# A change to a kernel

A Trainium2 kernel in raw Bass. Each change is traced through the code before it is run; then its result is given, and at the end why.

## The inputs

From the reference program:

~~~python
D_MODEL = 1024
BATCH = 1
SEQ = 256
DEPTH = 2
DEC_BATCH = 8
DEC_SEQ = 1
PAST_LEN = 1024
PAGE_SIZE = 128
N_A_LAYERS = DEPTH // 2
N_B_LAYERS = DEPTH - N_A_LAYERS
CHUNK = 128
D_SGU = 2 * D_MODEL
SGU_GROUPS = 8
SGU_GROUP_DIM = D_SGU // SGU_GROUPS
N_HEADS = 16
QK_NOPE_DIM = 128
QK_ROPE_DIM = 64
V_HEAD_DIM = 128
Q_LORA_RANK = 384
KV_LORA_RANK = 256
ROPE_THETA = 10000.0
D_FF = -(-8 * D_MODEL // (3 * 256)) * 256
ATTN_SCALE = (QK_NOPE_DIM + QK_ROPE_DIM) ** -0.5
EPS = 1e-6
Q_BLOCK = 128
kernel_name = "yoco_chunk_sgu_mla_decoder_step"
_drawn_inputs = setup_inputs
def setup_inputs(seed: int = 0) -> dict:
    key = jax.random.key(seed)
    ks = jax.random.split(key, 26)
    f32 = jnp.float32
    def w(k, shape, fan_in):
        return jax.random.normal(k, shape, f32) * fan_in ** -0.5
    def gain(k, shape):
        return 1.0 + 0.05 * jax.random.normal(k, shape, f32)
    n_pages = PAST_LEN // PAGE_SIZE
    n_used = DEC_BATCH * n_pages
    n_phys = n_used + max(1, n_used // 4)
    perm = jax.random.permutation(ks[3], n_phys)[:n_used]
    page_table = perm.reshape(DEC_BATCH, n_pages).astype(jnp.int32)
    return {
        "x_prompt": jax.random.normal(ks[0], (BATCH, SEQ, D_MODEL), f32),
        "x_sample": jax.random.normal(ks[1], (DEC_BATCH, DEC_SEQ, D_MODEL), f32),
        "cache_kv_latent": jax.random.normal(ks[2], (n_phys, PAGE_SIZE, KV_LORA_RANK), f32),
        "cache_k_rope": jax.random.normal(ks[4], (n_phys, PAGE_SIZE, QK_ROPE_DIM), f32),
        "page_table": page_table,
        "norm_mix": gain(ks[5], (DEPTH, D_MODEL)),
        "sgu_w_in": w(ks[6], (N_A_LAYERS, D_MODEL, 2 * D_SGU), D_MODEL),
        "sgu_v_norm": gain(ks[7], (N_A_LAYERS, D_SGU)),
        "sgu_w_s": 0.5 * w(ks[8], (N_A_LAYERS, SGU_GROUPS, CHUNK, CHUNK), CHUNK),
        "sgu_b_s": 1.0 + 0.1 * jax.random.normal(ks[9], (N_A_LAYERS, SGU_GROUPS, CHUNK), f32),
        "sgu_w_out": w(ks[10], (N_A_LAYERS, D_SGU, D_MODEL), D_SGU),
        "norm_ffn": gain(ks[11], (DEPTH, D_MODEL)),
        "ffn_w_in": w(ks[12], (DEPTH, D_MODEL, 2 * D_FF), D_MODEL),
        "ffn_w_out": w(ks[13], (DEPTH, D_FF, D_MODEL), D_FF),
        "kv_norm": gain(ks[14], (D_MODEL,)),
        "w_dkv": w(ks[15], (D_MODEL, KV_LORA_RANK + QK_ROPE_DIM), D_MODEL),
        "kv_latent_norm": gain(ks[16], (KV_LORA_RANK,)),
        "w_uk": w(ks[17], (KV_LORA_RANK, N_HEADS, QK_NOPE_DIM), KV_LORA_RANK),
        "w_uv": w(ks[18], (KV_LORA_RANK, N_HEADS, V_HEAD_DIM), KV_LORA_RANK),
        "w_dq": w(ks[19], (N_B_LAYERS, D_MODEL, Q_LORA_RANK), D_MODEL),
        "q_norm": gain(ks[20], (N_B_LAYERS, Q_LORA_RANK)),
        "w_uq": w(ks[21], (N_B_LAYERS, Q_LORA_RANK, N_HEADS * (QK_NOPE_DIM + QK_ROPE_DIM)), Q_LORA_RANK),
        "w_o": w(ks[22], (N_B_LAYERS, N_HEADS * V_HEAD_DIM, D_MODEL), N_HEADS * V_HEAD_DIM),
        "final_norm": gain(ks[23], (D_MODEL,)),
    }
def setup_inputs(seed=0):
    import zlib
    import numpy as np
    out = dict(_drawn_inputs(seed))
    spreads = {}
    factors = {'q_norm': 8.0}
    for name, (base, spread) in spreads.items():
        noise = np.random.default_rng([zlib.crc32(name.encode()), seed]).standard_normal(out[name].shape)
        drawn = base * np.exp(spread * noise) if base else spread * noise
        out[name] = __import__('jax').numpy.asarray(drawn.astype(out[name].dtype))
    for name, factor in factors.items():
        out[name] = (out[name] * factor).astype(out[name].dtype)
    return out
~~~

## The kernel

This version passes the check below. Parts that the changes do not touch are left out, as marked.

~~~python
from contextlib import ExitStack
import numpy as np
import concourse.bass as bass
from concourse import mybir
F32 = mybir.dt.float32
F32R = mybir.dt.float32r
I32 = mybir.dt.int32
ACT = mybir.ActivationFunctionType
ALU = mybir.AluOpType
AX = mybir.AxisListType.X
P = 128
D = 1024
NP_, NS = 256, 8
T = NP_ + NS
KD = D // P
# ... lines 16 to 20 left out
H = 16
PAIRS = H // 2
LAT, ROPE, NOPE = 256, 64, 128
KL = LAT // P
QR = 384
KQ = QR // P
# ... lines 27 to 35 left out
BLK = 8
SLAB = BLK * P
RING = 4
AHEAD = 3
BANKS = 4
FO = 3
X2_AT = 24736
# ... lines 43 to 49 stand in the diff
    _n += _chunks
SLABS = _s
NORMS = [("mix0", D, KD), ("v", DS, KS), ("ffn0", D, KD), ("mix1", D, KD), ("q", QR, KQ), ("lat", LAT, KL),
         ("ffn1", D, KD), ("final", D, KD)]
NQ = {name: q for q, (name, _, _) in enumerate(NORMS)}
ACC0 = [sum(n for _, _, n in NORMS[:q]) for q in range(len(NORMS))]
SQ0 = [sum(n for _, _, n in NORMS[:q]) for q in range(len(NORMS))]
STEPS = 2
def wait(eng, sem, c, i=0, k=0):
    if isinstance(i, int):
        if c + k * i > 0:
            eng.wait_ge(sem, c + k * i)
    else:
        eng.wait_ge(sem, i * k + c if k else c)
def build(nc, xT, w_stream, w_uv, gains, v_gain, lat_gain, q_gain, wsT, ws00_in, bs, cosT, sinT, w_ukT, pages, table,
          y_out, c_out, kr_out, v_out):
    with ExitStack() as ctx:
        def sb(name, shape, dt=F32, c=ctx):
            return c.enter_context(nc.sbuf_tensor(name, shape, dt))
        def sem(name):
            return ctx.enter_context(nc.semaphore(name))
        ps = ctx.enter_context(nc.psum_tensor("ps", [P, 8, 512], F32))
# ... lines 72 to 80 left out
        Ra, Rc, yr, total, cosb, sinb = (work[:, x, :] for x in range(6))
        sq = sb("sq", [P, 2, T])
        tt = sb("tt", [P, 3, T])
# ... lines 84 to 88 left out
        gl = sb("gl", [P, KL, 1])
# ... lines 90 to 127 left out
        ohi = sb("ohi", [P, H, T], F32R)
        olo = sb("olo", [P, H, T], F32R)
        qrhi = sb("qrhi", [P, PAIRS, T], F32R)
        qrlo = sb("qrlo", [P, PAIRS, T], F32R)
        cT = sb("cT", [P, KL, T])
        kr = sb("kr", [P, T])
        cThi = sb("cThi", [P, KL, NP_], F32R)
        cTlo = sb("cTlo", [P, KL, NP_], F32R)
        krzhi = sb("krzhi", [P, 2, NP_], F32R)
        krzlo = sb("krzlo", [P, 2, NP_], F32R)
        pg = sb("pg", [P, BUFS, PAGES, PAGE])
        qsl = sb("qsl", [P, KL, NS, H])
        qsr = sb("qsr", [P, 2, NS, H])
        qns = sb("qns", [P, H, NS])
        swap = work[:, 6, 0:P]
# ... lines 143 to 148 left out
        cqhi, vhi, pthi, khi = parts(xhi[:])
        cqlo, vlo, ptlo, klo = parts(xlo[:])
        acc = ps[:, 5, 0:T]
        Rq = tt[:, 2, :]
        pr = tt[:].rearrange("p a t -> p (a t)")[:, 0:6 * P].rearrange("p (e k) -> p e k", e=2)
# ... lines 154 to 157 left out
        qlt = flat[:, 0:4 * LAT].rearrange("p (a c) -> p a c", a=4)
        qrs = flat[:, 7 * T:7 * T + PAIRS * NS].rearrange("p (a s) -> p a s", a=PAIRS)
# ... lines 160 to 179 left out
        raw_ready = [sem(f"raw_ready{r}") for r in range(RING)]
        raw_first, hi_first, lo_first, xg_done = map(sem, ("raw_first", "hi_first", "lo_first", "xg_done"))
        h_in = [sem(f"h_in{q}") for q in range(KD // 2)]
        gains_in, sgu_in, rope_in, uk_in, uv_in, tab_in = map(
            sem, ("gains_in", "sgu_in", "rope_in", "uk_in", "uv_in", "tab_in"))
        pages_ready = [sem(f"pages_ready{r}") for r in range(BUFS)]
        v_saved, ckr_saved, y_saved = map(sem, ("v_saved", "ckr_saved", "y_saved"))
        const_done, wsm_done = map(sem, ("const_done", "wsm_done"))
        hi_ready, lo_ready, slab_used = map(sem, ("hi_ready", "lo_ready", "slab_used"))
        psum_read = sem("psum_read")
        sq_done, acc_done, sum_done, root_done, norm_step, rms_ready = map(
            sem, ("sq_done", "acc_done", "sum_done", "root_done", "norm_step", "rms_ready"))
        xhi_done, xlo_done = map(sem, ("xhi_done", "xlo_done"))
        gelu_done, wshi_done, wslo_done, vsr_done, vs_done, vt_done, vthi_done, vtlo_done = map(
            sem, ("gelu_done", "wshi_done", "wslo_done", "vsr_done", "vs_done", "vt_done", "vthi_done", "vtlo_done"))
        mix_done, mixr_done, mbs_done, gt_done, ghi_done, glo_done = map(
# ... lines 196 to 208 stand in the diff
        k_done, khi_done, klo_done, vhi_done, vlo_done = map(
            sem, ("k_done", "khi_done", "klo_done", "vhi_done", "vlo_done"))
        sc_done, max_done, nm_done, exp_done, ri_done, pn_done, pt_done, pthi_done, ptlo_done = map(
            sem, ("sc_done", "max_done", "nm_done", "exp_done", "ri_done", "pn_done", "pt_done", "pthi_done", "ptlo_done"))
        pv_done, ohi_done, olo_done = map(sem, ("pv_done", "ohi_done", "olo_done"))
        ssc_done, snm_done, sexp_done, spt_done, ptc_done, spv_done, os_done = map(
            sem, ("ssc_done", "snm_done", "sexp_done", "spt_done", "ptc_done", "spv_done", "os_done"))
        new_done, nst_done, nsn_done, cns_done, wz_done, mn_done, dd_done, ww_done, sum_step, wt_done = map(
            sem, ("new_done", "nst_done", "nsn_done", "cns_done", "wz_done", "mn_done", "dd_done", "ww_done",
                  "sum_step", "wt_done"))
        wnd_done, wtt_done, selw_done, ol_done, olc_done, olt_done, ols_done, uvs_done, ov_done, ovt_done, ohis_done, olos_done = map(
            sem, ("wnd_done", "wtt_done", "selw_done", "ol_done", "olc_done", "olt_done", "ols_done", "uvs_done", "ov_done", "ovt_done",
                  "ohis_done", "olos_done"))
        y_done, hg_done = map(sem, ("y_done", "hg_done"))
        XB = (6, 7, 4)
        X0 = {"mix0": 0, "ffn0": KD, "mix1": 2 * KD, "ffn1": 4 * KD}
        QA_S, QA_N = STAGES["qa"]
        PR_S = STAGES["pr"][0]
        WO_S = STAGES["wo"][0]
        MID = (0, 2, 3, 4, 6, 7, None, None)
        END = (1, None, None, 5, None, None, None, None)
        JOIN = 5
        def wait_query(e, x):
            if (KQ * x + KQ - 1) % BLK == BLK - 1:
                e.wait_ge(slab_used, QA_S + (KQ * x + KQ) // BLK)
            else:
# ... lines 235 to 240 stand in the diff
        @block.sync
        def _(sp):
            xk = xT.rearrange("(k p) t -> p k t", p=P)
            def load(c, i=0, k=0):
                wait(sp, lo_ready, c - RING + 1, i, k)
# ... lines 246 to 258 left out
            sp.dma_start(cosb[:], cosT).then_inc(rope_in, 16)
            sp.dma_start(sinb[:], sinT).then_inc(rope_in, 16)
            sp.dma_start(gl[:].rearrange("p k o -> p (k o)"), lat_gain).then_inc(rope_in, 16)
            sp.dma_start(gq[:].rearrange("p k o -> p (k o)"), q_gain).then_inc(rope_in, 16)
            sp.dma_start(tab[:], table).then_inc(tab_in, 16)
# ... lines 264 to 280 left out
            sp.wait_ge(slab_used, QA_S)
# ... lines 282 to 284 left out
            sp.wait_ge(ql_done, 2)
# ... lines 286 to 364 left out
        def _(act):
# ... lines 366 to 375 left out
            def table(function):
                at = next(tables)
                act.activation(idle[:, at:at + 1], one[:], function)
            def root(name, then=None):
                q = NQ[name]
                act.wait_ge(sum_done, q + 1)
                wait(act, rms_ready, q)
                act.activation(yr[:], ps[:, 4, 0:T], ACT.Abs_reciprocal_sqrt, bias=eps[:, 0:1],
                               scale=1.0 / NORMS[q][1]).then_inc(root_done, 1)
                if then:
                    table(then)
# ... lines 387 to 481 left out
            def residual(stage, name, per):
                s0, n0 = STAGES[stage]
                def chunk(m, i, k):
# ... lines 485 to 488 left out
                    wait(act, psum_read, n0 + m + 1, i, k)
# ... lines 490 to 492 left out
            def ffn_in(layer):
                s0, n0 = STAGES[f"fi{layer}"]
                A0 = KF * layer
                def pair(w, i):
# ... lines 497 to 499 left out
                    act.activation(sq[:, w % 2, :], ps[:, (n0 + 2 * w) % BANKS, 0:T], ACT.Silu).then_inc(silu_done, 1)
                    split(s0 + 2 * w + AHEAD + 1, i, 4)
                    wait(act, act_done, A0 + w + 1, i, 2)
                    act.activation(ahi[:, i * 2 + w, :], ps[:, (n0 + 2 * w + 1) % BANKS, 0:T],
                                   ACT.Copy).then_inc(ahi_done, 1)
# ... lines 505 to 519 left out
            for d in range(KQ):
                split(s0 + d + AHEAD)
                act.wait_ge(cqr_done, d + 1)
# ... lines 523 to 527 left out
            act.wait_ge(lat_done, 1)
            square(NQ["lat"], 0, ps[:, 6, 0:T])
            act.wait_ge(gqs_done, 1)
            for d in range(KQ):
                act.wait_ge(cqs_done, d + 1)
                act.activation(cqhi[:, d, :], ps[:, d, 0:T], ACT.Copy, scale=gq[:, d, :]).then_inc(cqhi_done, 1)
            act.wait_ge(lat_done, 2)
            square(NQ["lat"], 1, ps[:, 7, 0:T])
            split(s0 + 2 + AHEAD)
            def splits_up_to(c, done):
                for x in range(done, c):
                    split(x)
# ... lines 540 to 572 stand in the diff
                act.wait_ge(sc_done, 2 * p)
                act.activation(khi, key_views(4), ACT.Copy).then_inc(khi_done, 1)
            def values_high(p):
                act.wait_ge(slab_used, PR_S + p + 1)
                act.wait_ge(pv_done, p)
                act.activation(vhi, key_views(1), ACT.Copy).then_inc(vhi_done, 1)
            def exponentials(p, e):
                act.wait_ge(nm_done, 2 * p + e + 1)
                for part, (lo, hi_) in enumerate(((0, P), (P, 3 * P))):
                    act.activation(pr[:, e, lo:hi_], pr[:, e, lo:hi_], ACT.Exp, bias=nmh[:, e, part:part + 1],
                                   accum_out=rsh[:, e, part:part + 1]).then_inc(exp_done, 1)
            def turned_high(p, e):
                act.wait_ge(pt_done, 2 * p + e + 1)
                act.wait_ge(pv_done, p)
                act.activation(pthi[:, e, :], ps[:, 2 + e, 0:3 * P], ACT.Copy).then_inc(pthi_done, 1)
            def heads_high(p):
                act.wait_ge(pv_done, p + 1)
                act.activation(ohi[:, 2 * p:2 * p + 2, 0:NP_], key_views(0), ACT.Copy).then_inc(ohi_done, 1)
            def sample_exponentials(s):
                act.wait_ge(snm_done, s + 1)
                act.wait_ge(spt_done, s)
                act.activation(ps_, ps[:, 5, 0:2 * P], ACT.Exp, bias=nms[:, s:s + 1],
                               accum_out=rss[:, s:s + 1]).then_inc(sexp_done, 1)
            def sample_turned(s):
                act.wait_ge(spt_done, s + 1)
                act.wait_ge(spv_done, s)
                act.activation(pT, key_views(6)[:, :, 0:P], ACT.Copy).then_inc(ptc_done, 1)
            def sample_out(s):
# ... lines 601 to 606 stand in the diff
                    act.wait_ge(qlt_done, 1)
                    act.activation(qsl[:, 0].rearrange("p s (g j) -> p s g j", j=4),
                                   ps[:, 6, :].rearrange("p (g j s) -> p s g j", g=4, j=4)[:, 0:NS],
                                   ACT.Copy).then_inc(qsla_done, 1)
                if p and END[p - 1] is not None:
                    sample_turned(END[p - 1])
                exponentials(p, 1)
                if p == PAIRS - 1:
                    act.wait_ge(uvs_done, 1)
                    act.activation(ov, ps[:, 6, :], ACT.Copy).then_inc(ov_done, 1)
# ... lines 617 to 619 left out
                if p == JOIN + 1:
                    act.wait_ge(ol_done, 1)
                    act.activation(olt, ps[:, 7, :], ACT.Copy).then_inc(olc_done, 1)
# ... lines 623 to 628 left out
                else:
                    act.wait_ge(ovt_done, 1)
                    act.activation(ohi[:, :, NP_:T], ps[:, 4, :].rearrange("p (h s) -> p h s", h=H)[:, :, 0:NS],
                                   ACT.Copy).then_inc(ohis_done, 1)
# ... lines 633 to 636 left out
                if p == JOIN:
                    act.wait_ge(dd_done, 2)
                    act.activation(ww, dd, ACT.Exp).then_inc(ww_done, 1)
# ... lines 640 to 648 left out
        def _(dve):
            def lo_of(out, full, hi):
                return dve.tensor_tensor(out, full, hi.bitcast(F32), ALU.subtract)
            def add_square(q, m, i=0, k=0):
# ... lines 653 to 655 left out
                if isinstance(i, int) and m == 0:
                    dve.tensor_copy(acc, sq[:, 0, :]).then_inc(acc_done, 1)
                    return
                wait(dve, acc_done, ACC0[q] + m, i, k)
# ... lines 660 to 662 left out
                dve.tensor_tensor(total[:] if last else acc, acc, sq[:, m % 2, :], ALU.add).then_inc(acc_done, 1)
            def inverse_root(name, R):
                refined(NQ[name], ps[:, 4, 0:T], yr[:], R[:])
            def refined(q, square, y, R):
                dve.wait_ge(root_done, q + 1)
                n = NORMS[q][1]
                dve.scalar_tensor_tensor(out=square, in0=square, scalar=n * EPS, in1=y, op0=ALU.add,
                                         op1=ALU.mult).then_inc(norm_step, 1)
                dve.wait_ge(norm_step, STEPS * q + 1)
                dve.scalar_tensor_tensor(out=square, in0=square, scalar=-0.5 / n, in1=y, op0=ALU.mult,
                                         op1=ALU.mult).then_inc(norm_step, 1)
                dve.wait_ge(norm_step, STEPS * q + 2)
                dve.scalar_tensor_tensor(out=R, in0=square, scalar=1.5, in1=y, op0=ALU.add,
                                         op1=ALU.mult).then_inc(rms_ready, 1)
                dve.wait_ge(rms_ready, q + 1)
            def scaled(out, n, R, i=0, k=0, src=None):
                return dve.tensor_tensor(out, ps[:, n % BANKS, 0:T], R[:], ALU.mult).then_inc(psum_read, 1)
            def prepare(name, m, i=0, k=0):
                at = i * k + m if k else m
                add_square(NQ[name], m, i, k)
                if name != "final":
                    gained(name, m, at, i, k)
            def gained(name, m, at, i=0, k=0):
                per = 2 if name == "mix1" else 1
                for z, (gain, hi, lo) in enumerate(((name, xhi, xlo), ("kv", x2hi, x2lo))[:per]):
                    wait(dve, xhi_done, X0[name] + per * m + z + 1, i, per * k)
# ... lines 689 to 694 stand in the diff
                lo_of(xlo[:, m, :], ps[:, XB[m % 3], 0:T], xhi[:, m, :]).then_inc(xlo_done, 1)
            for m in range(KD):
                if m % 2 == 0:
                    dve.wait_ge(h_in[m // 2], 16)
                if m > 2:
                    dve.wait_ge(xlo_done, m - 2)
                dve.tensor_scalar(ps[:, XB[m % 3], 0:T], h[:, m, :], gn[:, G["mix0"], m, :], None,
                                  ALU.mult).then_inc(xg_done, 1)
# ... lines 703 to 746 left out
            dve.tensor_tensor(vs[:], vsr[:], Rv[:, 0:NS].unsqueeze(1).broadcast_to([P, KS, NS]),
                              ALU.mult).then_inc(vs_done, 1)
            dve.wait_ge(vs_done, 1)
            dve.tensor_tensor(vs[:], vs[:], gv[:].broadcast_to([P, KS, NS]), ALU.mult).then_inc(vs_done, 1)
            dve.wait_ge(vs_done, 2)
            by_group = lambda x: x.rearrange("p (g a) s -> p g (a s)", g=GROUPS)
            dve.tensor_tensor(by_group(mbs[:]), by_group(vs[:]), ws00[:].broadcast_to([P, GROUPS, 2 * NS]),
                              ALU.mult).then_inc(mbs_done, 1)
            dve.wait_ge(mbs_done, 1)
            dve.tensor_tensor(by_group(mbs[:]), by_group(mbs[:]), bsb[:, :, 0:1].broadcast_to([P, GROUPS, 2 * NS]),
                              ALU.add).then_inc(mbs_done, 1)
# ... lines 758 to 788 left out
            def residual(stage, name, per):
                s0, n0 = STAGES[stage]
                def chunk(m, i, k):
# ... lines 792 to 798 left out
            def ffn_in(layer):
                s0, n0 = STAGES[f"fi{layer}"]
                A0 = KF * layer
                def pair(w, i):
# ... lines 803 to 807 left out
                    dve.tensor_tensor(up, up, Ra[:], ALU.mult).then_inc(usc_done, 1)
                    wait(dve, usc_done, A0 + w + 1, i, 2)
                    wait(dve, silu_done, A0 + w + 1, i, 2)
                    dve.tensor_tensor(up, up, sq[:, w % 2, :], ALU.mult).then_inc(act_done, 1)
                    wait(dve, ahi_done, A0 + w + 1, i, 2)
                    lo_of(alo[:, i * 2 + w, :], up, ahi[:, i * 2 + w, :]).then_inc(alo_done, 1)
# ... lines 814 to 827 left out
            for e in range(2):
                other = slice(64 * (1 - e), 64 * (1 - e) + 64)
                dve.memset(krzhi[other, e, :].bitcast(F32), 0.0).then_inc(krz_done, 1)
                dve.memset(krzlo[other, e, :].bitcast(F32), 0.0).then_inc(krz_done, 1)
            dve.wait_ge(rope_in, 64)
            dve.tensor_scalar(gq[:], gq[:], SCALE, None, ALU.mult).then_inc(gqs_done, 1)
            inverse_root("mix1", Ra)
            for d in range(KQ):
                dve.wait_ge(slab_used, s0 + d + 1)
                dve.tensor_tensor(ps[:, d, 0:T], ps[:, d, 0:T], Ra[:], ALU.mult).then_inc(cqr_done, 1)
                add_square(NQ["q"], d)
            s0, n0 = STAGES["kv"]
            def latent(e):
                dve.wait_ge(slab_used, s0 + e + 1)
                c = ps[:, 6 + e, 0:T]
                dve.tensor_tensor(c, c, Ra, ALU.mult).then_inc(lat_done, 1)
            latent(0)
            inverse_root("q", Rq)
            def normed(d):
                dve.tensor_tensor(ps[:, d, 0:T], ps[:, d, 0:T], Rq, ALU.mult).then_inc(cqs_done, 1)
            def normed_low(d):
                dve.wait_ge(cqs_done, d + 1)
                dve.wait_ge(cqhi_done, d + 1)
                dve.scalar_tensor_tensor(out=cqlo[:, d, :], in0=ps[:, d, 0:T], scalar=gq[:, d, :],
                                         in1=cqhi[:, d, :].bitcast(F32), op0=ALU.mult,
                                         op1=ALU.subtract).then_inc(cqlo_done, 1)
# ... lines 854 to 861 left out
            for e in range(KL):
                add_square(NQ["lat"], e)
            kp = ps[:, 3, 0:T]
            dve.wait_ge(slab_used, s0 + 3)
            dve.tensor_tensor(kp, kp, Ra, ALU.mult).then_inc(krs_done, 1)
            dve.wait_ge(krs_done, 1)
            dve.wait_ge(cqlo_done, KQ)
            dve.tensor_tensor(Ra, kp, sinb, ALU.mult).then_inc(krsin_done, 1)
# ... lines 870 to 941 stand in the diff
                lo_of(vlo, key_views(1), vhi).then_inc(vlo_done, 1)
            def maximum(p, e):
                dve.wait_ge(sc_done, 2 * p + e + 1)
                if p:
                    dve.wait_ge(pt_done, 2 * p + e - 1)
                for part, (lo, hi_) in enumerate(((0, P), (P, 3 * P))):
                    dve.tensor_tensor_reduce(out=pr[:, e, lo:hi_], in0=ps[:, 2 + e, lo:hi_], in1=mask[:, lo:hi_], scale=1.0,
                                             scalar=NEG, op0=ALU.add, op1=ALU.max,
                                             accum_out=mxh[:, e, part:part + 1]).then_inc(max_done, 1)
                dve.wait_ge(max_done, 2 * (2 * p + e) + 2)
                dve.tensor_scalar(nmh[:, e, :], mxh[:, e, :], -1.0, None, ALU.mult).then_inc(nm_done, 1)
            def normal(p, e):
# ... lines 954 to 956 left out
                for part, (lo, hi_) in enumerate(((0, P), (P, 3 * P))):
                    dve.tensor_scalar(pr[:, e, lo:hi_], pr[:, e, lo:hi_], rih[:, e, part:part + 1], None,
                                      ALU.mult).then_inc(pn_done, 1)
            def turned_low(p, e):
                dve.wait_ge(pthi_done, 2 * p + e + 1)
                dve.wait_ge(pv_done, p)
                lo_of(ptlo[:, e, :], ps[:, 2 + e, 0:3 * P], pthi[:, e, :]).then_inc(ptlo_done, 1)
            def heads_low(p):
                dve.wait_ge(ohi_done, p + 1)
                lo_of(olo[:, 2 * p:2 * p + 2, 0:NP_], key_views(0), ohi[:, 2 * p:2 * p + 2, 0:NP_]).then_inc(olo_done, 1)
# ... lines 967 to 970 left out
            def differences():
# ... lines 972 to 975 left out
                dve.tensor_tensor(nst, ps[0:NS, 5, 0:P].rearrange("p (s h) -> p s h", s=NS), off_diag[:],
                                  ALU.add).then_inc(nst_done, 1)
# ... lines 978 to 987 left out
            def weights():
                dve.wait_ge(ww_done, 1)
                dve.tensor_tensor(lw, sums, ww[:, 0:4, :], ALU.mult).then_inc(sum_step, 1)
                dve.wait_ge(sum_step, 1)
                dve.tensor_reduce(l4, lw.rearrange("p j h -> p h j"), AX, ALU.add).then_inc(sum_step, 1)
                dve.wait_ge(sum_step, 2)
                dve.tensor_tensor(ll, l4, ww[:, 4, :], ALU.add).then_inc(sum_step, 1)
# ... lines 995 to 998 left out
                dve.tensor_tensor(wt[:, :, 0:H], ww[:, 0:4, :], rr.unsqueeze(1).broadcast_to([NS, 4, H]),
                                  ALU.mult).then_inc(wt_done, 1)
                dve.tensor_tensor(wn, ww[:, 4, :], rr, ALU.mult).then_inc(sum_step, 1)
                dve.wait_ge(sum_step, 5)
                dve.tensor_tensor(wnd, on_diag[:], wn.unsqueeze(1).broadcast_to([NS, NS, H]), ALU.mult).then_inc(wnd_done, 1)
            def spread():
                dve.wait_ge(wtt_done, 1)
# ... lines 1006 to 1012 stand in the diff
                maximum(p, 0)
                maximum(p, 1)
                if p == 0:
                    dve.wait_ge(qlt_done, 2)
                    dve.tensor_copy(qsl[:, 1].rearrange("p s (g j) -> p s g j", j=4),
# ... lines 1018 to 1029 left out
                else:
                    dve.wait_ge(ohis_done, 1)
                    lo_of(olo[:, :, NP_:T], ps[:, 4, :].rearrange("p (h s) -> p h s", h=H)[:, :, 0:NS],
                          ohi[:, :, NP_:T]).then_inc(olos_done, 1)
                if p == JOIN:
                    differences()
                if p == JOIN + 1:
                    dve.wait_ge(olt_done, 1)
                    dve.tensor_copy(ols, ps[:, 5, :].rearrange("p (c s k) -> p c k s", c=KL, s=NS)[:, :, 0:H]).then_inc(
# ... lines 1039 to 1046 left out
            for m in range(0, KD, 2):
                dve.wait_ge(hg_done, m + 2)
                dve.tensor_tensor(h[:, m:m + 2, :], h[:, m:m + 2, :], Ra[:].unsqueeze(1).broadcast_to([P, 2, T]),
                                  ALU.mult).then_inc(y_done, 2)
        @block.tensor
        def _(pe):
# ... lines 1053 to 1056 left out
            def main(c, n, blocks, rhs, i=0, ks=0, kn=0, ready=None, part=None, bank_free=True, bank=None):
                if bank_free and (not part or part[0] == 0):
                    wait(pe, psum_read, n - BANKS + 1, i, kn)
# ... lines 1060 to 1070 left out
            def norm_sum(name):
                q = NQ[name]
                wait(pe, rms_ready, q)
                pe.wait_ge(acc_done, ACC0[q] + NORMS[q][2])
# ... lines 1075 to 1180 left out
            for d in range(KQ):
# ... lines 1182 to 1184 left out
            s0, n0 = STAGES["kv"]
            for e in range(3):
                main(s0 + e, n0 + e, KD, lambda b: (x2hi[:, b, :], x2lo[:, b, :]),
                     ready=x_ready("mix1", 2, 1) if e == 0 else None, bank_free=False, bank=(6, 7, 3)[e])
                if e == 0:
                    norm_sum("q")
            def query_chunk(p, z):
# ... lines 1192 to 1203 stand in the diff
                    if j == 0:
                        pe.wait_ge(lo_ready, s + 1)
                    if x == 0:
                        pe.wait_ge(cqlo_done, b + 1)
                    w = slice(j * P, j * P + P)
                    last = passes(ps[:, z, 0:T], whi[:, s % RING, w], wlo[:, s % RING, w],
                                  cqhi[:, b, :], cqlo[:, b, :], b == 0, b == KQ - 1)
                    if j == BLK - 1:
                        last.then_inc(slab_used, 1)
                    elif b == KQ - 1:
# ... lines 1214 to 1238 stand in the diff
                if p:
                    pe.wait_ge(klo_done, p)
                for c in range(KL):
                    w = slice((KL * e + c) * P, (KL * e + c + 1) * P)
                    last = passes(ps[:, 4, e * NP_:(e + 1) * NP_], whi[:, s, w], wlo[:, s, w], cThi[:, c, :],
                                  cTlo[:, c, :], c == 0, c == KL - 1)
# ... lines 1245 to 1259 left out
            def scores(p):
                pe.wait_ge(klo_done, p + 1)
                if p:
                    pe.wait_ge(ptlo_done, 2 * p)
                for e in range(2):
# ... lines 1265 to 1271 left out
                    last.then_inc(sc_done, 1)
# ... lines 1273 to 1277 left out
            def attend(p):
# ... lines 1279 to 1281 left out
                for e in range(2):
                    pe.wait_ge(ptlo_done, 2 * p + e + 1)
                    w = slice(e * P, e * P + P)
                    passes(ps[:, 0, e * NP_:(e + 1) * NP_], vhi[:, 0, w], vlo[:, 0, w], pthi[:, e, 0:NP_],
                           ptlo[:, e, 0:NP_], True, False)
                    last = passes(ps[:, 0, e * NP_ + P:(e + 1) * NP_], vhi[:, 1, w], vlo[:, 1, w],
                                  pthi[:, e, NP_:3 * P], ptlo[:, e, NP_:3 * P], False, True)
# ... lines 1289 to 1295 stand in the diff
                        last = pe.matmul(ps[32 * j:32 * j + NS, 6 + g // 2, g % 2 * LAT:(g % 2 + 1) * LAT],
                                         qns[:, 4 * g + j, :], ukT[:, 4 * g + j, :], start=True, stop=True)
                    if g % 2:
                        last.then_inc(ql_done, 1)
            def turn_sample_queries():
                pe.wait_ge(qla_done, 1)
                pe.wait_ge(qlb_done, 1)
                for c in range(KL):
                    for g in range(4):
                        last = pe.transpose(ps[:, 6 + c, g * P:(g + 1) * P], qlt[:, g, c * P:(c + 1) * P], ident[:])
                    last.then_inc(qlt_done, 1)
            def sample_scores(s):
                b = s % BUFS
                pe.wait_ge(pages_ready[b], 16 * PAGES * (s // BUFS + 1))
                if s == 0:
                    pe.wait_ge(qsla_done, 1)
                    pe.wait_ge(qslb_done, 1)
                    pe.wait_ge(qsr_done, 6)
# ... lines 1314 to 1378 left out
            def sample_heads():
# ... lines 1380 to 1382 left out
                for g in range(4):
                    for c in range(KL):
                        for j in range(4):
                            hd = 4 * g + j
                            last = pe.matmul(ps[32 * j:32 * j + NS, 6, g * P:(g + 1) * P], ols[:, c, hd, :],
                                             uvraw[:, KL * hd + c, :], start=c == 0, stop=c == KL - 1)
                last.then_inc(uvs_done, 1)
            def turn_sample_heads():
                pe.wait_ge(klo_done, PAIRS)
                pe.wait_ge(ov_done, 1)
# ... lines 1393 to 1404 stand in the diff
                if p == 0:
                    turn_sample_queries()
                if p and END[p - 1] is not None:
                    turn_probs(END[p - 1])
                if p == JOIN + 1:
                    turn_weights()
                if p == PAIRS - 1:
# ... lines 1412 to 1437 left out
            out_product("wo", 2, KS, lambda b: (ohi[:, b, :], olo[:, b, :]), lambda b: pe.wait_ge(olo_done, b // 2 + 1))
            ffn(1)
            q = NQ["final"]
            pe.wait_ge(rms_ready, q)
            pe.wait_ge(acc_done, ACC0[q] + KD - 1)
            pe.matmul(ps[:, 4, 0:T], ones[:], total[:], start=True, stop=False)
            pe.wait_ge(sq_done, SQ0[q] + KD)
            pe.matmul(ps[:, 4, 0:T], ones[:], sq[:, (KD - 1) % 2, :], start=False, stop=True).then_inc(sum_done, 1)
# ... lines 1446 to 1452 left out
def kernel(**inputs):
# ... lines 1454 to 1456 left out
    f32 = np.float32
    w_in = x["sgu_w_in"][0]
    parts = [_slabs(w_in[:, DS:], 1), _slabs(w_in[:, :DS], 1), _slabs(x["sgu_w_out"][0], 2)]
    def ffn(layer):
        w = x["ffn_w_in"][layer]
        both = np.stack([_slabs(w[:, :FF], 1), _slabs(w[:, FF:], 1)], axis=1)
        return [both.reshape(-1, P, SLAB), _slabs(x["ffn_w_out"][layer], FO)]
    parts += ffn(0)
    parts.append(_slabs(x["w_dq"][0], 1))
    parts.append(_slabs(np.concatenate([x["w_dkv"], x["w_dkv"][:, LAT:]], axis=1), 1))
    w_uq = x["w_uq"][0].reshape(KQ, P, H, NOPE + ROPE)
# ... lines 1468 to 1475 stand in the diff
        a, b = 2 * p, 2 * p + 1
        slab = np.concatenate([uk[a], uk[b], np.stack([uv[a, 0], uv[b, 0], uv[a, 1], uv[b, 1]])])
        parts.append(slab.transpose(1, 0, 2).reshape(1, P, SLAB))
    parts.append(_slabs(x["w_o"][0], 2))
    parts += ffn(1)
    w_stream = np.concatenate(parts, axis=0)
    assert w_stream.shape[0] == SLABS
    rows = lambda g: np.ascontiguousarray(g.reshape(-1, P).T)
    gains = np.stack([x["norm_mix"][0], x["norm_mix"][1], x["norm_ffn"][0], x["norm_ffn"][1], x["kv_norm"],
                      x["final_norm"]])
    pos = np.concatenate([np.arange(NP_, dtype=f32), np.full(NS, PAST, f32)])
# ... lines 1487 to 1522 left out
~~~

## The check

Each version is built for the chip and then run in the instruction-level simulator with its race detector on. The run must end, and the outputs must be finite and agree with the reference within bounds. A version can fail by a data race, a semaphore race, a deadlock, NaN or inf, wrong values, a read of memory that it has not written, or a refusal by the build. The simulator fills memory that was never written with NaN and refuses most reads of bytes that still belong to an earlier tile.

## Change 1, to the kernel above

~~~diff
--- before.py
+++ after.py
@@ -43,7 +43,7 @@
 STAGES = {}
 _s = _n = 0
 for _name, _chunks, _slabs in (("v", KS, KS), ("u", KS, KS), ("so", KD, 2 * KD), ("fi0", 0, 2 * KF),
-                               ("fo0", KD, FO * KD), ("dq", KQ, KQ), ("kv", 3, 3), ("qa", 3 * PAIRS, 3 * PAIRS * KQ // BLK), ("pr", 0, PAIRS),
+                               ("fo0", KD, FO * KD), ("dq", KQ, KQ), ("kv", 3, 3), ("qa", 0, 3 * PAIRS * KQ // BLK), ("pr", 0, PAIRS),
                                ("wo", KD, 2 * KD), ("fi1", 0, 2 * KF), ("fo1", KD, FO * KD)):
     STAGES[_name] = (_s, _n)
     _s += _slabs
@@ -196,13 +196,13 @@
             sem, ("mix_done", "mixr_done", "mbs_done", "gt_done", "ghi_done", "glo_done"))
         mbc_done, gsc_done, usc_done = map(sem, ("mbc_done", "gsc_done", "usc_done"))
         silu_done, act_done, ahi_done, alo_done = map(sem, ("silu_done", "act_done", "ahi_done", "alo_done"))
-        swap_done, cqr_done, lat_done, cqs_done, cqhi_done, cqlo_done, krs_done, krsin_done, krswap_done, kr_done, krz_done, krhi_done, krlo_done = map(
-            sem, ("swap_done", "cqr_done", "lat_done", "cqs_done", "cqhi_done", "cqlo_done", "krs_done", "krsin_done", "krswap_done", "kr_done", "krz_done", "krhi_done",
+        swap_done, cqr_done, lat_done, cqs_done, cqhi_done, cqlo_done, krs_done, krsin_done, krswap_done, krsum_done, kr_done, krz_done, krhi_done, krlo_done = map(
+            sem, ("swap_done", "cqr_done", "lat_done", "cqs_done", "cqhi_done", "cqlo_done", "krs_done", "krsin_done", "krswap_done", "krsum_done", "kr_done", "krz_done", "krhi_done",
                   "krlo_done"))
         gqs_done, c_done, ct_done, cthi_done, ctlo_done, zero_done = map(
             sem, ("gqs_done", "c_done", "ct_done", "cthi_done", "ctlo_done", "zero_done"))
-        q_done, qnhi_done, rope_cos, rope_sin, rope_swap, qr_done, qrhi_done = map(
-            sem, ("q_done", "qnhi_done", "rope_cos", "rope_sin", "rope_swap", "qr_done", "qrhi_done"))
+        q_done, qnhi_done, qlow_done, rope_cos, rope_sin, rope_swap, qr_done, qrhi_done, qrlo_done = map(
+            sem, ("q_done", "qnhi_done", "qlow_done", "rope_cos", "rope_sin", "rope_swap", "qr_done", "qrhi_done", "qrlo_done"))
         qns_done, qrs_done, qsr_done, ql_done, qla_done, qlb_done, qlt_done, qsla_done, qslb_done = map(
             sem, ("qns_done", "qrs_done", "qsr_done", "ql_done", "qla_done", "qlb_done", "qlt_done", "qsla_done",
                   "qslb_done"))
@@ -235,6 +235,8 @@
                 e.wait_ge(q_done, x + 1 - (x + 1) // BLK)
         def kr_ready(e):
             e.wait_ge(kr_done, 1)
+        def turned_bank(p):
+            return ps[:, 5 if p % 2 else 3, 0:T]
         def key_views(bank):
             return ps[:, bank, :].rearrange("p (b k) -> p b k", b=2)
         block = ctx.enter_context(nc.Block())
@@ -540,33 +542,36 @@
                 return max(c, done)
             def turned_queries(p):
                 act.wait_ge(qr_done, p + 1)
-                act.activation(qrhi[:, p, :], ps[:, 3, 0:T], ACT.Copy).then_inc(qrhi_done, 1)
+                act.activation(qrhi[:, p, :], turned_bank(p), ACT.Copy).then_inc(qrhi_done, 1)
             def queries(p, done):
-                for x in range(3 * p, 3 * p + 3):
+                done = splits_up_to(QA_S + KQ * 3 * p // BLK + AHEAD + 1, done)
+                for e in range(2):
+                    x = 3 * p + 1 + e
                     done = splits_up_to(QA_S + KQ * x // BLK + AHEAD + 1, done)
-                    if x % 3 < 2:
-                        wait_query(act, x)
-                        act.activation(ohi[:, 2 * p + x % 3, :], ps[:, x % 3, 0:T],
-                                       ACT.Copy).then_inc(qnhi_done, 1)
-                    if x % 3 == 0 and p:
-                        turned_queries(p - 1)
+                    wait_query(act, x)
+                    act.activation(qns[:, 2 * p + e, :], ps[:, 1 + e, NP_:T], ACT.Copy).then_inc(qns_done, 1)
+                    act.activation(ohi[:, 2 * p + e, :], ps[:, 1 + e, 0:T], ACT.Copy).then_inc(qnhi_done, 1)
                 return done
             done = queries(0, QA_S + AHEAD)
-            root("lat", ACT.Exp)
-            done = queries(1, done)
-            act.wait_ge(c_done, KL)
-            act.activation(cThi[:], ps[:, 6:8, 0:NP_], ACT.Copy).then_inc(cthi_done, 1)
-            act.activation(cT[:], ps[:, 6:8, 0:T], ACT.Copy).then_inc(ct_done, 1)
-            done = queries(2, done)
-            kr_ready(act)
+            root("lat")
+            act.wait_ge(krsum_done, 1)
             act.wait_ge(krz_done, 4)
             for e in range(2):
-                act.activation(krzhi[64 * e:64 * e + 64, e, :], kr[64 * e:64 * e + 64, 0:NP_],
+                act.activation(krzhi[64 * e:64 * e + 64, e, :], ps[64 * e:64 * e + 64, 5, 0:NP_],
                                ACT.Copy).then_inc(krhi_done, 1)
-            for p in range(3, PAIRS):
-                done = queries(p, done)
-            act.wait_ge(ql_done, 1)
-            act.activation(qlt[:, 0:2, :], key_views(6), ACT.Copy).then_inc(qla_done, 1)
+            act.activation(kr[:], ps[:, 5, 0:T], ACT.Copy).then_inc(kr_done, 1)
+            done = queries(1, done)
+            table(ACT.Exp)
+            for g in range(1, PAIRS // 2):
+                turned_queries(2 * g - 2)
+                turned_queries(2 * g - 1)
+                done = queries(2 * g, done)
+                if g == 1:
+                    act.wait_ge(c_done, KL)
+                    act.activation(cThi[:], ps[:, 6:8, 0:NP_], ACT.Copy).then_inc(cthi_done, 1)
+                    act.activation(cT[:], ps[:, 6:8, 0:T], ACT.Copy).then_inc(ct_done, 1)
+                done = queries(2 * g + 1, done)
+            turned_queries(PAIRS - 2)
             turned_queries(PAIRS - 1)
             def keys_high(p):
                 act.wait_ge(k_done, p + 1)
@@ -601,6 +606,8 @@
                 act.wait_ge(spv_done, s + 1)
                 act.activation(os_[:, s, :], ps[:, 7, 0:LAT], ACT.Copy).then_inc(os_done, 1)
             keys_high(0)
+            act.wait_ge(ql_done, 1)
+            act.activation(qlt[:, 0:2, :], key_views(6), ACT.Copy).then_inc(qla_done, 1)
             for p in range(PAIRS):
                 exponentials(p, 0)
                 if p == 0:
@@ -689,6 +696,7 @@
                     dve.scalar_tensor_tensor(out=lo[:, at, :], in0=h[:, at, :], scalar=gn[:, G[gain], at, :],
                                              in1=hi[:, at, :].bitcast(F32), op0=ALU.mult,
                                              op1=ALU.subtract).then_inc(xlo_done, 1)
+            dve.memset(ps[:, 5:8, :], 0.0).then_inc(zero_done, 1)
             dve.wait_ge(gains_in, 16)
             def first_low(m):
                 dve.wait_ge(xhi_done, m + 1)
@@ -870,72 +878,84 @@
             dve.tensor_tensor(tt[:, 0, :], kp, cosb, ALU.mult).then_inc(psum_read, KQ + 3)
             def keys_turned():
                 dve.wait_ge(krswap_done, 1)
-                dve.tensor_tensor(kr[:], ps[:, 5, 0:T], tt[:, 0, :], ALU.add).then_inc(kr_done, 1)
+                dve.tensor_tensor(ps[:, 5, 0:T], ps[:, 5, 0:T], tt[:, 0, :], ALU.add).then_inc(krsum_done, 1)
+            def keys_turned_low():
+                dve.wait_ge(krsum_done, 1)
+                for e in range(2):
+                    dve.wait_ge(krhi_done, e + 1)
+                    lo_of(krzlo[64 * e:64 * e + 64, e, :], ps[64 * e:64 * e + 64, 5, 0:NP_],
+                          krzhi[64 * e:64 * e + 64, e, :]).then_inc(krlo_done, 1)
+            def latents():
+                dve.wait_ge(rms_ready, NQ["lat"] + 1)
+                for c in range(KL):
+                    chunk = ps[:, 6 + c, 0:T]
+                    dve.scalar_tensor_tensor(out=chunk, in0=chunk, scalar=gl[:, c, :], in1=Rc, op0=ALU.mult,
+                                             op1=ALU.mult).then_inc(c_done, 1)
+            def latents_low():
+                dve.wait_ge(cthi_done, 1)
+                dve.wait_ge(ct_done, 1)
+                dve.wait_ge(c_done, KL)
+                lo_of(cTlo[:], ps[:, 6:8, 0:NP_], cThi[:]).then_inc(ctlo_done, 1)
+            def query_rope(p):
+                wait_query(dve, 3 * p)
+                dve.tensor_tensor(tt[:, 1 + p % 2, :], ps[:, 0, 0:T], sinb, ALU.mult).then_inc(rope_sin, 1)
+                dve.tensor_tensor(sq[:, p % 2, :], ps[:, 0, 0:T], cosb, ALU.mult).then_inc(rope_cos, 1)
             def query_low(p, e):
                 dve.wait_ge(qnhi_done, 2 * p + e + 1)
-                lo_of(olo[:, 2 * p + e, :], ps[:, e, 0:T], ohi[:, 2 * p + e, :]).then_inc(psum_read, 1)
+                lo_of(olo[:, 2 * p + e, :], ps[:, 1 + e, 0:T], ohi[:, 2 * p + e, :]).then_inc(qlow_done, 1)
             def query_turned(p):
-                turned = ps[:, 3, 0:T]
                 dve.wait_ge(rope_cos, p + 1)
                 dve.wait_ge(rope_swap, p + 1)
-                dve.tensor_tensor(turned, turned, sq[:, p % 2, :], ALU.add).then_inc(qr_done, 1)
+                dve.tensor_tensor(turned_bank(p), turned_bank(p), sq[:, p % 2, :], ALU.add).then_inc(qr_done, 1)
+            def query_turned_low(p):
                 dve.wait_ge(qrhi_done, p + 1)
-                lo_of(qrlo[:, p, :], turned, qrhi[:, p, :]).then_inc(psum_read, 1)
-            def queries(p):
-                query_low(p, 0)
-                if p:
-                    query_turned(p - 1)
-                query_low(p, 1)
-                if p == PAIRS - 1:
-                    dve.wait_ge(psum_read, QA_N + 3 * p + 2)
-                    dve.tensor_tensor(qns[:], ohi[:, :, NP_:T].bitcast(F32), olo[:, :, NP_:T].bitcast(F32),
-                                      ALU.add).then_inc(qns_done, 1)
-                plain = ps[:, 2, 0:T]
-                wait_query(dve, 3 * p + 2)
-                dve.tensor_tensor(tt[:, 1 + p % 2, :], plain, sinb, ALU.mult).then_inc(rope_sin, 1)
-                dve.tensor_tensor(sq[:, p % 2, :], plain, cosb, ALU.mult).then_inc(rope_cos, 1)
-            queries(0)
+                lo_of(qrlo[:, p, :], turned_bank(p), qrhi[:, p, :]).then_inc(qrlo_done, 1)
+            query_rope(0)
+            query_low(0, 0)
+            query_low(0, 1)
+            keys_turned()
             inverse_root("lat", Rc)
-            for c in range(KL):
-                chunk = ps[:, 6 + c, 0:T]
-                dve.scalar_tensor_tensor(out=chunk, in0=chunk, scalar=gl[:, c, :], in1=Rc, op0=ALU.mult,
-                                         op1=ALU.mult).then_inc(c_done, 1)
-            queries(1)
-            keys_turned()
-            dve.wait_ge(cthi_done, 1)
-            dve.wait_ge(ct_done, 1)
-            dve.wait_ge(c_done, KL)
-            lo_of(cTlo[:], ps[:, 6:8, 0:NP_], cThi[:]).then_inc(ctlo_done, 1)
-            queries(2)
-            for e in range(2):
-                dve.wait_ge(krhi_done, e + 1)
-                lo_of(krzlo[64 * e:64 * e + 64, e, :], kr[64 * e:64 * e + 64, 0:NP_],
-                      krzhi[64 * e:64 * e + 64, e, :]).then_inc(krlo_done, 1)
-            queries(3)
-            dve.wait_ge(ct_done, 1)
-            dve.wait_ge(ctlo_done, 1)
-            dve.wait_ge(acc_done, ACC0[NQ["lat"]] + KL)
-            dve.memset(ps[:, 5:8, :], 0.0).then_inc(zero_done, 1)
-            queries(4)
-            dve.memset(qsr[ROPE:P, 0], 0.0).then_inc(qsr_done, 1)
-            dve.memset(qsr[0:ROPE, 1], 0.0).then_inc(qsr_done, 1)
-            for p in range(5, PAIRS):
-                queries(p)
+            keys_turned_low()
+            query_rope(1)
+            query_low(1, 0)
+            query_low(1, 1)
+            for g in range(1, PAIRS // 2):
+                query_turned(2 * g - 2)
+                query_turned(2 * g - 1)
+                query_rope(2 * g)
+                query_turned_low(2 * g - 2)
+                query_turned_low(2 * g - 1)
+                if g == 1:
+                    latents()
+                query_low(2 * g, 0)
+                query_low(2 * g, 1)
+                query_rope(2 * g + 1)
+                query_low(2 * g + 1, 0)
+                if g == 1:
+                    latents_low()
+                if g == 2:
+                    dve.memset(qsr[ROPE:P, 0], 0.0).then_inc(qsr_done, 1)
+                    dve.memset(qsr[0:ROPE, 1], 0.0).then_inc(qsr_done, 1)
+                query_low(2 * g + 1, 1)
+            for p in (PAIRS - 2, PAIRS - 1):
+                query_turned(p)
+            for p in (PAIRS - 2, PAIRS - 1):
+                query_turned_low(p)
+            def keys_low(p):
+                dve.wait_ge(khi_done, p + 1)
+                dve.wait_ge(sc_done, 2 * p)
+                lo_of(klo, key_views(4), khi).then_inc(klo_done, 1)
+            keys_low(0)
+            dve.wait_ge(qrlo_done, PAIRS)
+            dve.tensor_tensor(qrs, qrhi[:, :, NP_:T].bitcast(F32), qrlo[:, :, NP_:T].bitcast(F32),
+                              ALU.add).then_inc(qrs_done, 1)
             dve.wait_ge(ql_done, 2)
             dve.tensor_copy(qlt[:, 2:4, :], key_views(7)).then_inc(qlb_done, 1)
-            query_turned(PAIRS - 1)
-            dve.wait_ge(psum_read, QA_N + 3 * PAIRS)
-            dve.tensor_tensor(qrs, qrhi[:, :, NP_:T].bitcast(F32), qrlo[:, :, NP_:T].bitcast(F32),
-                              ALU.add).then_inc(qrs_done, 1)
             dve.wait_ge(qrs_done, 1)
             for z in range(2):
                 for e in range(2):
                     dve.tensor_copy(qsr[64 * z:64 * z + 64, z].rearrange("p s (a e) -> p a s e", e=2)[:, :, :, e],
                                     qrs[64 * e:64 * e + 64]).then_inc(qsr_done, 1)
-            def keys_low(p):
-                dve.wait_ge(khi_done, p + 1)
-                dve.wait_ge(sc_done, 2 * p)
-                lo_of(klo, key_views(4), khi).then_inc(klo_done, 1)
             def values_low(p):
                 dve.wait_ge(vhi_done, p + 1)
                 dve.wait_ge(pv_done, p)
@@ -1006,7 +1026,6 @@
                 dve.tensor_tensor(selw, strips[:].unsqueeze(1).broadcast_to([P, NS, H]),
                                   ps[:, 5, 3 * P:3 * P + NS].unsqueeze(2).broadcast_to([P, NS, H]),
                                   ALU.mult).then_inc(selw_done, 1)
-            keys_low(0)
             for p in range(PAIRS):
                 if p == JOIN + 1:
                     weights()
@@ -1192,12 +1211,10 @@
                 x = 3 * p + z
                 if p == 0:
                     pe.wait_ge(cqlo_done, z + 1)
-                elif z == 2:
+                elif z == 0:
                     pe.wait_ge(rope_cos, p)
-                elif z == 1:
-                    pe.wait_ge(psum_read, QA_N + (3 * p - 1 if p > 1 else 2))
                 else:
-                    pe.wait_ge(psum_read, QA_N + (3 * p - 3 if p > 1 else 1))
+                    pe.wait_ge(qlow_done, 2 * p - 2 + z)
                 for b in range(KQ):
                     at = KQ * x + b
                     s, j = QA_S + at // BLK, at % BLK
@@ -1214,25 +1231,31 @@
                         last.then_inc(q_done, 1)
             def query_swap(p):
                 pe.wait_ge(rope_sin, p + 1)
-                pe.wait_ge(psum_read, QA_N + (3 * p + 1 if p else 0))
-                pe.matmul(ps[:, 3, 0:T], swap, tt[:, 1 + p % 2, :], start=True,
-                          stop=True).then_inc(rope_swap, 1)
+                if p == 0:
+                    pe.wait_ge(psum_read, QA_N)
+                elif p == 1:
+                    pe.wait_ge(krlo_done, 2)
+                    kr_ready(pe)
+                else:
+                    pe.wait_ge(qrlo_done, p - 1)
+                pe.matmul(turned_bank(p), swap, tt[:, 1 + p % 2, :], start=True, stop=True).then_inc(rope_swap, 1)
             def queries(p):
-                query_chunk(p, 0)
-                if p:
-                    query_swap(p - 1)
-                query_chunk(p, 1)
-                query_chunk(p, 2)
+                for z in range(3):
+                    query_chunk(p, z)
             queries(0)
             pe.wait_ge(cqs_done, KQ)
             norm_sum("lat")
-            queries(1)
             pe.wait_ge(krsin_done, 1)
-            pe.wait_ge(acc_done, ACC0[NQ["lat"]] + KL)
             pe.wait_ge(swap_done, 4)
             pe.matmul(ps[:, 5, 0:T], swap, Ra, start=True, stop=True).then_inc(krswap_done, 1)
-            for p in range(2, PAIRS):
+            queries(1)
+            for p in range(2, PAIRS, 2):
+                query_swap(p - 2)
+                query_swap(p - 1)
                 queries(p)
+                queries(p + 1)
+            query_swap(PAIRS - 2)
+            query_swap(PAIRS - 1)
             def keys(p, e):
                 s = (PR_S + p) % RING
                 pe.wait_ge(lo_ready, PR_S + p + 1)
@@ -1289,7 +1312,9 @@
                 last.then_inc(pv_done, 1)
             def sample_queries():
                 pe.wait_ge(zero_done, 1)
-                pe.wait_ge(qns_done, 1)
+                pe.wait_ge(ct_done, 1)
+                pe.wait_ge(ctlo_done, 1)
+                pe.wait_ge(qns_done, H)
                 pe.wait_ge(uk_in, 16)
                 for g in range(4):
                     for j in range(4):
@@ -1393,12 +1418,12 @@
                 for g in range(4):
                     last = pe.transpose(ps[:, 4, g * P:(g + 1) * P], ov[:, g * P:(g + 1) * P], ident[:])
                 last.then_inc(ovt_done, 1)
-            sample_queries()
-            query_swap(PAIRS - 1)
             pe.wait_ge(ctlo_done, 1)
             for e in range(2):
                 keys(0, e)
-            pe.wait_ge(psum_read, QA_N + 3 * PAIRS)
+            sample_queries()
+            pe.wait_ge(qlow_done, 2 * PAIRS)
+            pe.wait_ge(qrlo_done, PAIRS)
             pe.wait_ge(krlo_done, 2)
             for p in range(PAIRS):
                 scores(p)
@@ -1468,8 +1493,8 @@
     blocks = []
     for p in range(PAIRS):
         a, b = 2 * p, 2 * p + 1
+        blocks.append(np.concatenate([w_uq[:, :, a, NOPE:], w_uq[:, :, b, NOPE:]], axis=-1))
         blocks += [w_uq[:, :, a, :NOPE], w_uq[:, :, b, :NOPE]]
-        blocks.append(np.concatenate([w_uq[:, :, a, NOPE:], w_uq[:, :, b, NOPE:]], axis=-1))
     parts.append(np.concatenate(blocks).reshape(-1, BLK, P, P).transpose(0, 2, 1, 3).reshape(-1, P, SLAB))
     uk, uv = (x[w].reshape(KL, P, H, P).transpose(2, 0, 1, 3) for w in ("w_uk", "w_uv"))
     for p in range(PAIRS):
~~~

### Trace

1. Hunks in order.
- STAGES: "qa" chunks drop from 24 to 0, so every later psum_read base falls by 24.
- Semaphores: krsum_done, qlow_done and qrlo_done are added.
- `turned_bank(p)`: bank 3 for even p, bank 5 for odd p.
- ACT: rope bank 0, nope banks 1 and 2; qns is written per head; krzhi and kr are read from bank 5; swaps are paired; the qla copy moves after `keys_high(0)`.
- DVE: the memset of banks 5:8 moves to the start; the sum in `keys_turned` goes into bank 5 instead of kr; latents, query order and keys_low(0) move.
- PE: new bank waits in query_chunk and query_swap; krswap comes before `queries(1)`; `sample_queries` comes after keys(0).
- Host: the rope block comes first in each triple of w_uq.

2. psum_read totals. The old qa section added 2 + 1 per p, 24 in all. The new one adds none, and the table says 0. After `then_inc(psum_read, KQ + 3)` the count is QA_N. "wo" starts at QA_N, and 24 % 4 = 0, so its banks are unchanged. These counts agree.

3. Weight order and q_done. Chunk 3p is rope in both the host blocks and `query_rope`, and chunks 3p+1 and 3p+2 are heads 2p and 2p+1. A chunk ends a slab when 3x+2 = 7 mod 8, so x = 7, 15, 23. `wait_query` takes slab_used QA_S+3, +6, +9 there. The last split bound is QA_S + 69//8 + 4 = QA_S+12, as before.

4. Is each query bank free on reuse? For p=1, z=0 needs rope_cos 1, which follows the sine read on the same queue. z=1 needs qlow_done 1 and z=2 needs 2. For p=7 the counts are rope_cos 7, qlow 13 and 14. ACT reads qns before ohi, and the DVE low part waits for qnhi_done, so both ACT reads are finished. Scores on banks 2 and 3 wait for qlow 16 and qrlo 8. Closed.

5. Swap banks. Swap(0) on bank 3 waits for psum_read QA_N, the last reader of kp. Swap(1) on bank 5 waits for krlo_done 2 and kr_done 1. Swap(2) waits for qrlo 1, swap(3) for 2, swap(7) for 6, each the low part of p-2. tt slot 1+p%2 is rewritten by query_rope(2g) only after query_turned(2g-2) and query_turned(2g-1) wait for rope_swap 2g-1 and 2g.

6. Can the new order deadlock? PE: queries(0), norm_sum, krswap, queries(1), swaps 0 and 1, queries(2) and (3). DVE: rope(0), two lows, keys_turned, root, keys_turned_low, rope(1). ACT: queries(0), root, krz copies, kr, queries(1). Each wait points to an earlier item of another list. At g=1 `latents()` precedes the DVE low part of p=2, and ACT takes cT between queries(2) and (3). `latents_low` stands after low(3,0), which needs ACT past cT. No cycle. At the end keys(0) needs slab PR_S, split during queries(7), before any ql_done wait on ACT. What sp does around `ql_done` is only partly printed.

7. The early memset. Is anything left NaN or erased? It precedes the first xg write to bank 6 on the same queue, and acc in bank 5 comes later. Later values in banks 6 and 7 are finite, and the sample matmuls use start=True on the rows later picked out by `[:, 0:NS]`. The transposes carry finite leftovers only. sample_queries now waits for ct_done and ctlo_done, the last readers of banks 6 and 7.

8. krswap into bank 5. The removed `acc_done` wait was ACC0[lat]+KL. `norm_sum("lat")` just before contains `pe.wait_ge(acc_done, ACC0[q] + NORMS[q][2])`, the same count, so the wait is replaced.

9. The operand tt[:, 0, :] of `keys_turned`. It is written by DVE: `dve.tensor_tensor(tt[:, 0, :], kp, cosb, ALU.mult).then_inc(psum_read, KQ + 3)`. The read is `dve.tensor_tensor(ps[:, 5, 0:T], ps[:, 5, 0:T], tt[:, 0, :], ALU.add)`. Which wait on the DVE covers the write?
- `wait_query(dve, 0)`: q_done from PE, whose queries(0) waited only on cqlo_done (issued before the write) and lo_ready.
- `query_low(0, 0)` and `(0, 1)`: qnhi_done from ACT, which again follows q_done.
- `krswap_done`: PE waited there for krsin_done, swap_done, acc_done and rms_ready. krsin is the DVE instruction just before the tt write; the others are earlier still.
None carries psum_read QA_N. PE first waits for that in query_swap(0), after queries(1).

10. Before the change, `queries(1)` came first on DVE. PE's chunk (1,0) waited for psum_read QA_N+1 and DVE's `wait_query(dve, 5)` followed it, so the write was ordered. The change moves `keys_turned` ahead of `query_rope(1)` on DVE and krswap ahead of `queries(1)` on PE, so no such chain stands before the read.

11. Does in-order issue close it? The Trainium skill, on the VectorE page, says the drain does not make a same-engine read after a write safe; a semaphore or one intervening op cleared the stale read when measured. Four DVE ops stand between here, so silicon would probably give right values. A detector that follows semaphores still sees an unordered pair. The kernel waits even in comparable spaced cases, such as `dve.wait_ge(rope_cos, p + 1)` before sq is read.

12. Second place, bank 5. ACT issues krzhi e=0, krzhi e=1, then `act.activation(kr[:], ps[:, 5, 0:T], ACT.Copy)`. DVE `keys_turned_low` waits only for krsum_done 1 and krhi_done e+1, then reads bank 5 on partitions 64e to 64e+63. Nothing orders that against the kr copy. The PSUM page counts ACT and DVE reads of one bank and quadrant as a collision. Between them DVE has three root steps and ACT two copies, so a real overlap depends on timing. For cT the DVE waits for both cthi_done and ct_done; kr has no such wait.

13. Remaining places. qlt lies in flat 0:1024, written after ql_done, itself after ctlo_done. qns_done reaches H = 16 from two increments per p. `table(ACT.Exp)` keeps the number of table slots. No fault in these.

14. Weighing. Arithmetic and counts hold, so wrong values or a hang look unlikely. The unordered tt[:, 0, :] read is present on every schedule and is met first. The unordered bank 5 reads follow shortly. The forecast is a data race, with the doubt resting on whether the detector accepts spaced accesses on one queue and parallel PSUM reads.

Verdict before the run: it fails with a data race (chance of passing: 35 in 100).

### Result

The version failed with a data race.

~~~text
RaceCondition: Single-core race (core 0)
WRITE(ps) without proper synchronization with prior op WRITE(ps) which is DVE instruction #1, but this WRITE is only synchronized with DVE instructions through #0.
Prior Instruction I-2968 : DVE Memset out=[dt.float32@ps_set+2560:[[4096, 128], [1, 1536]]] mode=Const constant=0  update:S[zero_done]++1
Current Instruction I-2971 : DVE TensorScalarPtr wait:S[h_in0]>=16 out=[dt.float32@ps_set+3072:[[4096, 128], [1, 264]]] in=[dt.float32@h_set:[[2112, 128], [1, 264]], dt.float32@gn_set:[[48, 128], [1, 1]]] op0=AluOpType.mult reverse0=False op1=AluOpType.bypass reverse1=False apply_transpose=False is_tensor_scalar_addr=False is_scalar_tensor_tensor=False is_tensor_tensor_scan=False negate_second_output=False  update:S[xg_done]++1
~~~

## Trying a fix

The message names I-2968, the DVE memset that moved to the start, and I-2971, the DVE multiply for m = 0. The memset covers byte 2560 of the printed set onward; the multiply's 3072 lies inside its 1536 columns, in bank 6, the first of `XB`. Between them stand waits on `gains_in` and `h_in0`, both fed by loads, so no wait covers the memset. Step 7 relied on queue order, which the detector does not accept between two overlapping writes on DVE. The moved memset line set it off. A repair can wait for `zero_done` before any later DVE write; one wait there covers banks 5, 6 and 7. The same slip stands at step 9's `tt[:, 0, :]`, and in `query_rope(2 * g)`, which overwrites `sq` just read by `query_turned`. Step 12's bank 5 reads also lack `kr_done`.

~~~diff
--- before.py
+++ after.py
@@ -698,4 +698,5 @@
                                              op1=ALU.subtract).then_inc(xlo_done, 1)
             dve.memset(ps[:, 5:8, :], 0.0).then_inc(zero_done, 1)
+            dve.wait_ge(zero_done, 1)
             dve.wait_ge(gains_in, 16)
             def first_low(m):
@@ -879,7 +880,9 @@
             def keys_turned():
                 dve.wait_ge(krswap_done, 1)
+                dve.wait_ge(psum_read, QA_N)
                 dve.tensor_tensor(ps[:, 5, 0:T], ps[:, 5, 0:T], tt[:, 0, :], ALU.add).then_inc(krsum_done, 1)
             def keys_turned_low():
                 dve.wait_ge(krsum_done, 1)
+                kr_ready(dve)
                 for e in range(2):
                     dve.wait_ge(krhi_done, e + 1)
@@ -923,4 +926,5 @@
                 query_turned(2 * g - 2)
                 query_turned(2 * g - 1)
+                dve.wait_ge(qr_done, 2 * g)
                 query_rope(2 * g)
                 query_turned_low(2 * g - 2)
~~~

Each added wait counts increments already issued: the memset's own, QA_N from the cosine product, `kr_done` from ACT copies that need only `krsum_done` and `krz_done`, and 2g from `query_turned`. None depends on a later DVE instruction, so no deadlock should follow. The psum_read total rests on step 2's count. What remains doubtful is a fault hidden behind the first, above all where shared memory or the sample path is left out; passing is somewhat likelier than failing. Chance of passing: 62 in 100.

The patched version passed the check.

The run confirms the missing wait on `zero_done`; the patched version was not run on a chip. The patch cures the fault and keeps the early memset. It adds order: later DVE work waits for the memset, `keys_turned` for the cosine product, `keys_turned_low` for the `kr` copy, and `query_rope(2 * g)` for both sums. No run tested any of the four added waits alone. Of the later DVE writes, the wait is owed only to those that overlap the memset, not to "any later DVE write". "byte 2560" is false: these offsets count elements, 512 to a bank.

## Why change 1 failed

The rule comes from the message: queue order on DVE does not count as synchronisation between two overlapping writes. A wait or an explicit drain must cover the earlier one, and `dve.wait_ge(xlo_done, m - 2)` starts only at m = 3. In the earlier kernel the memset stood after these writes, behind waits for `ct_done`, `ctlo_done` and `acc_done`.

Harm on a chip is unclear and not run. The Trainium skill's VectorE page says the drain is no visibility fence and measures stale reads after writes on one engine; the pair here is two writes.

The trace in hindsight. The forecast was right, but by a wrong cause: steps 9 and 12 named other pairs. Step 7 met the real pair and let it go with "precedes the first xg write to bank 6 on the same queue". Step 14, "is met first", is false: I-2971 comes long before `keys_turned`. Step 6, "split during queries(7)", is false: PR_S = QA_S+9 is split in `queries(5)`, where x = 16 gives the bound QA_S+10. Step 6 also noted partly unprinted `sp` waits. The first run stopped before the pairs of steps 9 and 12, so whether the detector objects to them stays untested; the patched version orders both, with `dve.wait_ge(psum_read, QA_N)` and `kr_ready(dve)`.

To carry over. When a DVE write is moved ahead of other DVE writes, compare the exact elements it covers with each following write and, where two overlap, find a wait or an explicit drain that covers the earlier one, directly or through another engine, because this checker does not accept queue order between two overlapping DVE writes.
